# A change to a kernel

A Trainium2 kernel in Tile. Each change is traced through the code before it is run; then its result is given, and at the end why.

## The inputs

From the reference program:

~~~python
D_MODEL = 1024
BATCH = 1
SEQ = 256
DEPTH = 1
GRID_W = 64
CTX_LEN = 256
D_MIX = D_MODEL
D_FOURIER = D_MIX // 4
FOURIER_GROUPS = 4
D_FG = D_FOURIER // FOURIER_GROUPS
HEAD_DIM = 64
NA_HEADS = (D_MIX // 2) // HEAD_DIM
D_NA = NA_HEADS * HEAD_DIM
D_CONV = D_MIX - D_FOURIER - D_NA
CONV_WIDTH = 3
D_IN_PROJ = D_FOURIER + 3 * D_NA + 3 * D_CONV
NA_KH = 8
NA_KW = 16
NA_QB = 16
NA_KB = 32
N_GROUPS = 4
EXPERTS_PER_GROUP = 8
N_EXPERTS = N_GROUPS * EXPERTS_PER_GROUP
TOP_K = 2
D_EXPERT = 512
EPS = 1e-6
NEG_INF = -1e30
kernel_name = "hybrid_fourier_natten_shortconv_hmoe_dit"
_drawn_inputs = setup_inputs
def setup_inputs(seed: int = 0) -> dict:
    key = jax.random.key(seed)
    ks = jax.random.split(key, 24)
    d = D_MODEL
    nrm = lambda k, shape, s: jax.random.normal(k, shape, jnp.float32) * s
    return {
        "x": nrm(ks[0], (BATCH, SEQ, d), 1.0),
        "c": nrm(ks[1], (BATCH, d), 1.0),
        "ctx": nrm(ks[2], (BATCH, CTX_LEN, d), 1.0),
        "c_ctx": nrm(ks[3], (d,), 1.0),
        "w_ada": nrm(ks[4], (DEPTH, d, 6 * d), 0.5 * d ** -0.5),
        "b_ada": nrm(ks[5], (DEPTH, 6 * d), 0.02),
        "norm1": 1.0 + nrm(ks[6], (DEPTH, d), 0.05),
        "norm2": 1.0 + nrm(ks[7], (DEPTH, d), 0.05),
        "w_in": nrm(ks[8], (DEPTH, d, D_IN_PROJ), d ** -0.5),
        "w_fourier": nrm(ks[9], (DEPTH, D_FOURIER, D_FOURIER), D_FOURIER ** -0.5),
        "w_conv": nrm(ks[10], (DEPTH, CONV_WIDTH, D_CONV), CONV_WIDTH ** -0.5),
        "rpb": nrm(ks[11], (DEPTH, NA_HEADS, 2 * NA_KH - 1, 2 * NA_KW - 1), 0.1),
        "w_out": nrm(ks[12], (DEPTH, D_MIX, d), D_MIX ** -0.5),
        "w_rg": nrm(ks[13], (DEPTH, d, N_GROUPS), d ** -0.5),
        "b_rg": nrm(ks[14], (DEPTH, N_GROUPS), 0.01),
        "w_re": nrm(ks[15], (DEPTH, d, N_EXPERTS), d ** -0.5),
        "b_re": nrm(ks[16], (DEPTH, N_EXPERTS), 0.01),
        "w_gate": nrm(ks[17], (DEPTH, N_EXPERTS, d, D_EXPERT), d ** -0.5),
        "w_up": nrm(ks[18], (DEPTH, N_EXPERTS, d, D_EXPERT), d ** -0.5),
        "w_down": nrm(ks[19], (DEPTH, N_EXPERTS, D_EXPERT, d), D_EXPERT ** -0.5),
        "norm_final": 1.0 + nrm(ks[20], (d,), 0.05),
    }
def setup_inputs(seed=0):
    import zlib
    import numpy as np
    out = dict(_drawn_inputs(seed))
    spreads = {}
    factors = {'norm2': 2.891, 'rpb': 8.0, 'b_rg': 8.0, 'b_re': 5.854}
    for name, (base, spread) in spreads.items():
        noise = np.random.default_rng([zlib.crc32(name.encode()), seed]).standard_normal(out[name].shape)
        drawn = base * np.exp(spread * noise) if base else spread * noise
        out[name] = __import__('jax').numpy.asarray(drawn.astype(out[name].dtype))
    for name, factor in factors.items():
        out[name] = (out[name] * factor).astype(out[name].dtype)
    return out
~~~

## The kernel

This version passes the check below. Parts that the changes do not touch are left out, as marked.

~~~python
import math
from contextlib import ExitStack
import numpy as np
import concourse.bass as bass
import concourse.tile as tile
from concourse import mybir
from concourse.masks import make_identity
from concourse._compat import with_exitstack
F32 = mybir.dt.float32
F32R = mybir.dt.float32r
BF16 = mybir.dt.bfloat16
I32 = mybir.dt.int32
U32 = mybir.dt.uint32
AF = mybir.ActivationFunctionType
OP = mybir.AluOpType
AX = mybir.AxisListType
PSUM = bass.MemoryType.PSUM
P = 128
D = 1024
SEQ = 256
NJ = D // P
HEADS = 8
DH = 64
GW = 64
ROWS = SEQ // GW
# ... lines 26 to 31 left out
NEG = -1e30
# ... lines 33 to 36 left out
CA = {}
_n = 0
for _name, _w in (("c", 8), ("cc", 8), ("n1", 8), ("b1", 16), ("mask", 64), ("g8", 128), ("rp", 56),
                  ("n2", 8), ("b2", 16), ("nf", 8), ("conv", 6), ("br", 40), ("wr", 320)):
    CA[_name] = slice(_n, _n + _w)
    _n += _w
CA_W = _n
CB = {}
_n = 0
for _name, _w in (("dft", 512), ("bd", 256), ("wf", 512)):
    CB[_name] = slice(_n, _n + _w)
    _n += _w
CB_W = _n
@with_exitstack
def tile_kernel(ctx: ExitStack, tc: tile.TileContext, x, cx, small_a, small_b, b_g1, b_g2, w_ada, w_in, w_out, w_gu, w_dn, out):
    nc = tc.nc
    PE, DVE, ACT, POOL, SP = nc.tensor, nc.vector, nc.scalar, nc.gpsimd, nc.sync
    ctx.enter_context(tc.manual_schedule())
    keep = ctx.enter_context(tc.tile_pool(name="keep", bufs=1, side="left"))
    slabs = ctx.enter_context(tc.tile_pool(name="slabs", bufs=1, side="left"))
    pro = ctx.enter_context(ExitStack())
    pp = pro.enter_context(tc.tile_pool(name="pre", bufs=1, side="right"))
    ps = pro.enter_context(tc.tile_pool(name="ps", bufs=1, space=PSUM))
    def bank(shape=(P, 512)):
        return ps.tile(list(shape), F32, name="b", tag="b", bufs=8)
    def blk(i, n=P):
        return slice(i * n, (i + 1) * n)
    live = set()
    more = []
    def take(name, dt=F32):
        if more and more[-1] is None:
            more[-1] = name
            return more[0].tile([P, 4096], dt, name=name, tag="slab", bufs=1)
        assert len(live) < NSLAB, sorted(live)
        live.add(name)
        return slabs.tile([P, 4096], dt, name=name, tag="slab", bufs=NSLAB)
    def hold(name, dt=F32):
        t = take(name, dt)
        POOL.tensor_copy(t[:, 0:1], zero)
        return t
    queue = []
# ... lines 78 to 85 stand in the diff
    queue.reverse()
    loaded = {}
    spare = [0]
    def pump():
        while queue:
# ... lines 91 to 97 stand in the diff
            queue.pop()
            if kind == "ctx":
                for t in range(2):
                    SP.dma_start(cs[:, t, :], src[blk(t), :])
            elif piece:
# ... lines 103 to 109 stand in the diff
                    SP.dma_start(v[0][:, q, :, a:b], v[1][:, q, :, a:b])
            elif kind == "gu1" and i == NE - 1:
                v = [w.rearrange("p (s j f) -> p s j f", s=2, j=4) for w in (loaded[kind, i], src)]
                for j in range(4):
                    SP.dma_start(v[0][:, :, j, :], v[1][:, :, j, :])
            else:
                SP.dma_start(loaded[kind, i], src)
    def drop(*names):
        for n in names:
            if more and more[-1] == n:
                more[-1] = None
            else:
                live.remove(n)
    xs = keep.tile([P, 2, D], F32, name="xs")
    sa = keep.tile([P, CA_W], F32, name="sa")
    rg = sa[:, 0:256]
    SP.dma_start(sa, small_a)
    for t in range(2):
        SP.dma_start(xs[:, t, :], x[blk(t), :])
    slab_c = take("c")
    cs = slab_c[:, 0:2048].rearrange("p (t f) -> p t f", t=2)
# ... lines 131 to 139 stand in the diff
    r1 = ct.rearrange("p m n -> p (m n)")
    bq = slab_g[:, 3332:3844]
    for q in range(2):
        ACT.dma_start(bq[32 * q:32 * q + 1, :], b_g1[q:q + 1])
    slab_a = take("a")
    bt = slab_a[:, 0:3072].rearrange("p (h r c) -> p h r c", h=HEADS, r=6)
    qt = slab_a[:, 3072:4096].rearrange("p (m n) -> p m n", m=4)
    rq = [slab_a[:, 3072 + 128 * i:3200 + 128 * i] for i in range(2)]
    ut = take("u").rearrange("p (j n) -> p j n", j=NJ)
    uhl = [take("uh", F32R).rearrange("p (j n) -> p j n", j=NJ), take("ul", F32R).rearrange("p (j n) -> p j n", j=NJ)]
    acc = pp.tile([P, 2048], F32, name="acc")
    pump()
    ident = keep.tile([P, P], F32, name="ident")
    make_identity(nc, ident)
    ones = keep.tile([P, P], F32, name="ones")
    DVE.memset(ones, 1.0)
    onesb = keep.tile([P, P], BF16, name="onesb")
    DVE.memset(onesb, 1.0)
    cst = keep.tile([P, 8], F32, name="cst")
    eps, zero, rr, most = cst[:, 0:1], cst[:, 1:2], cst[:, 2:4], cst[:, 4:5]
    DVE.memset(eps, EPS)
    DVE.memset(zero, 0.0)
    DVE.memset(sct, 0.0)
    io_i = acc[:, 0:P].bitcast(I32)
    POOL.iota(io_i, pattern=[[1, P]], base=0, channel_multiplier=-1)
    iota_e = keep.tile([P, NE], F32, name="iota_e")
    POOL.iota(iota_e, pattern=[[1, NE]], base=0, channel_multiplier=0, allow_small_or_imprecise_dtypes=True)
    iota_r = keep.tile([P, CAP], F32, name="iota_r")
    POOL.tensor_scalar(iota_r, iota_e[:, 0:CAP], -OFF, None, op0=OP.add)
    trib = keep.tile([P, P], BF16, name="trib")
    POOL.tensor_scalar(trib, io_i, 0.0, None, op0=OP.is_gt)
    def inv_rms(dst, ss):
        ACT.activation(dst, ss, AF.Sqrt, bias=eps, scale=1.0 / D)
        DVE.reciprocal(dst, dst)
    def normalise(src):
        for s in range(2):
            st = pp.tile([P, 2], F32, name="st", bufs=2)
            ACT.activation(xnb[s], src[:, s, :], AF.Square, accum_out=st[:, 0:1])
            inv_rms(st[:, 1:2], st[:, 0:1])
            DVE.tensor_scalar(xnb[s], src[:, s, :], st[:, 1:2], None, op0=OP.mult)
    def transposed(n0):
        for s in range(2):
            for h in range(2):
                pt = bank((P, 4, P))
                for j in range(4):
                    PE.transpose(pt[:, j, :], xnb[s][:, blk(4 * h + j)], ident)
                (ACT.copy if h else DVE.tensor_copy)(ut[:, 4 * h:4 * h + 4, n0 + s * P:n0 + (s + 1) * P], pt)
    ACT.activation(sct[:, :, 0], sa[:, CA["c"]], AF.Silu)
    ACT.activation(sct[:, :, 1], sa[:, CA["cc"]], AF.Silu)
    scx = keep.tile([P, NJ], F32, name="scx")
    DVE.tensor_copy(scx, sct[:, :, 0])
    normalise(xs)
    transposed(0)
    g8 = slab_a[0:96, 3328:3392].bitcast(BF16)
    DVE.tensor_copy(g8, sa[0:96, CA["g8"]])
    rp = sa[0:96, CA["rp"]]
    rpb3 = slab_a[0:96, 3392:3420].bitcast(BF16)
    rh = slab_a[0:96, 3420:3448].bitcast(BF16)
    rt = slab_a[0:96, 3448:3504]
    DVE.tensor_copy(rpb3[0:32], rp[0:32])
    for i in (1, 2):
        s = slice(32 * i, 32 * i + 32)
        DVE.tensor_copy(rh[s], rp[s])
        DVE.tensor_tensor(rt[s], rp[s], rh[s], OP.subtract)
        if i == 1:
            DVE.tensor_copy(rpb3[s], rt[s])
        else:
            DVE.tensor_copy(rh[s], rt[s])
            DVE.tensor_tensor(rpb3[s], rt[s], rh[s], OP.subtract)
    def band(g):
        pb = bank((64, 8, 64))
        for i in range(8):
            ck = 8 * g + i
# ... lines 213 to 223 stand in the diff
            for q in range(4):
                PE.matmul(pa[blk(q, 32), 0:128], sct[:, j, :], w[:, j, blk(q)], start=(j == 0), stop=(j == NJ - 1))
        drop(f"ada0_{t}")
    def columns(r, n, pick):
        pt = bank((P, n // P, P))
        for cb in range(n // P):
# ... lines 230 to 239 stand in the diff
    def first_rows(c):
        pa = bank()
        ada_pe(c, pa)
        pump()
        ACT.copy(rq[c % 2], pa[:, 0:128])
    def first_columns(c):
        js = blk(c, 2)
        columns(rq[c % 2], 128, lambda v: DVE.tensor_tensor(m1[:, :, :, js], v[:, 0:2, :, 0].rearrange("p s (k c) -> p s k c", k=2),
                                                               b1[:, None, :, js].to_broadcast([P, 2, 2, 2]), OP.add))
        n1 = sa[:, CA["n1"]][:, js]
        DVE.scalar_tensor_tensor(a1[:, :, js], a1[:, :, js], 1.0, n1[:, None, :].to_broadcast([P, 2, 2]), op0=OP.add, op1=OP.mult)
    def modulate(s, *js):
        n = slice(s * SEQ, (s + 1) * SEQ)
        for j in js:
            u = ut[:, j, n]
            DVE.tensor_scalar(u, u, a1[:, s, j:j + 1], sh1[:, s, j:j + 1], op0=OP.mult, op1=OP.add)
            ACT.copy(uhl[0][:, j, n], u)
        for j in js:
            DVE.tensor_tensor(uhl[1][:, j, n], ut[:, j, n], uhl[0][:, j, n].bitcast(F32), OP.subtract)
    pieces = [("ada1", t, 2 * t + jj, h) for t in range(4) for jj in range(2) for h in range(2)]
    pieces += [("ada2", t, 4 * (t % 2) + jj, 0) for t in range(3) for jj in range(4)]
    def sums(n):
        for _ in range(n):
            kind, t, j, h = pieces.pop(0)
            k = 2 if kind == "ada1" else 4
            w = loaded[kind, t].rearrange("p (j f) -> p j f", j=k)[:, j % k, blk(h, D)]
            a = acc[:, blk(h, D)] if kind == "ada1" else acc2
            if j == 0:
                DVE.tensor_scalar(a, w, scx[:, j:j + 1], None, op0=OP.mult)
            else:
                DVE.scalar_tensor_tensor(a, w, scx[:, j:j + 1], a, op0=OP.mult, op1=OP.add)
            if j % k == k - 1 and (h == 1 or kind == "ada2"):
                drop(f"{kind}_{t}")
# ... lines 273 to 283 stand in the diff
    split = {}
    def ahead(n):
        while len(split) <= min(n, len(chunks) - 1):
            kind, i, c = chunks[len(split)]
            src = loaded[kind, i][:, blk(c, 1024)]
            ws = pp.tile([P, 2, 1024], F32R, name="ws", tag="ws", bufs=3)
            ACT.copy(ws[:, 0], src)
            DVE.tensor_tensor(ws[:, 1], src, ws[:, 0].bitcast(F32), OP.subtract)
            split[kind, i, c] = ws
            if c == 3:
                drop(f"{kind}_{i}")
                pump()
    def project(i, c, outs, mid=None):
        ahead(min(chunks.index(("in", i, c)) + 1, 19))
        ws = split["in", i, c].rearrange("p s (j f) -> p s j f", j=2)
        for jj in range(2):
            j = 2 * c + jj
            for parts in outs:
                for m, (po, cols, toks, wst) in enumerate(parts):
                    for n, (a, b) in enumerate(TERMS):
                        wv, uv = ws[:, a if wst else b, jj, cols], uhl[b if wst else a][:, j, toks]
                        PE.matmul(po, wv if wst else uv, uv if wst else wv, start=(j == 0 and m == 0 and n == 0),
                                  stop=(j == NJ - 1 and m == len(parts) - 1 and n == 2))
            if mid and jj == 0:
                mid()
    XT, ALL = slice(0, SEQ), slice(0, 512)
    ahead(0)
    first_rows(0)
    first_columns(0)
    modulate(0, 0, 1)
    normalise(cs)
    pf, pg = bank((P, 2, SEQ)), bank((P, 2, SEQ))
    fgb = [[(pf[:, t, :], XT, blk(t), False) for t in range(2)], [(pg[:, m, :], blk(2 + m), XT, True) for m in range(2)]]
    pk = [bank() for m in range(4)]
    keys = [[(pk[m], blk(m), ALL, True)] for m in range(4)]
    for c in range(4):
        project(0, c, fgb)
        if c == 0:
            transposed(SEQ)
            drop("c")
            pump()
        modulate(1, 2 * c, 2 * c + 1)
        if c < 3:
            first_rows(c + 1)
        def mid():
            first_columns(c + 1)
            modulate(0, 2 * c + 2, 2 * c + 3)
            band(2 * c)
            band(2 * c + 1)
        def last():
            band(6)
            band(7)
        if c == 3:
            drop("u")
            DVE.tensor_copy(ft, pf)
            ACT.copy(gbt, pg)
            slab_kv = hold("kv")
            spare[0] = 0
            pump()
        if c == 1:
            spare[0] = 1
        project(1, c, keys, mid if c < 3 else last)
    def mixed(j, src):
        ACT.copy(cat[:, 0, j, :], src)
        DVE.tensor_tensor(cat[:, 1, j, :], src, cat[:, 0, j, :].bitcast(F32), OP.subtract)
    kt = slab_kv[:, 0:2048].rearrange("p (m n) -> p m n", m=4)
# ... lines 350 to 423 stand in the diff
            for hh in range(2):
                h = 2 * m + hh
# ... lines 426 to 435 stand in the diff
        first, last = i == 20, i == 27
        ws = split["out", n // 4, n % 4].rearrange("p s (h f) -> p s h f", h=2)
        for t in ts:
            for h in range(2):
                if first:
# ... lines 441 to 540 stand in the diff
    ACT.activation(rr, zero.to_broadcast([P, 2]), AF.Sqrt)
    lg = keep.tile([P, 2, 8 + NE], F32, name="lg")
    gl, le = lg[:, :, 0:8], lg[:, :, 8:]
    ss = keep.tile([P, 4], F32, name="ss")
    junk = pp.tile([P, 2, D], F32, name="junk", tag="ws", bufs=3)
    mg = keep.tile([P, 2, 8], F32, name="mg")
    ig = keep.tile([P, 2, 8], U32, name="ig")
    sm = keep.tile([P, 2, 16], F32, name="sm")
    ng = keep.tile([P, 2, NG], F32, name="ng")
    me = keep.tile([P, 2, 8], F32, name="me")
    ie = keep.tile([P, 2, 8], U32, name="ie")
    oh = keep.tile([P, 2, 2, NE], F32, name="oh")
    msk = keep.tile([P, 2, NE], BF16, name="msk")
    cmb = keep.tile([P, 2, NE], F32, name="cmb")
    rk = keep.tile([P, 2, NE], F32, name="rk")
# ... lines 556 to 562 stand in the diff
            (DVE.tensor_copy if h else ACT.copy)(x1t[:, 4 * h:4 * h + 4, blk(t)], pt)
        for h in range(2):
            ACT.activation(junk[:, t, blk(h, 512)], xs[:, t, blk(h, 512)], AF.Square, accum_out=ss[:, 2 * t + h:2 * t + h + 1])
        DVE.tensor_tensor(rr[:, t:t + 1], ss[:, 2 * t:2 * t + 1], ss[:, 2 * t + 1:2 * t + 2], OP.add)
        inv_rms(rr[:, t:t + 1], rr[:, t:t + 1])
    pls = {}
    def logits(t):
        pl = pls[t] = bank((P, 40))
        for j in range(NJ):
            PE.matmul(pl, x1t[:, j, blk(t)], wr[:, j, :], start=(j == 0), stop=(j == NJ - 1))
    def route(t):
        lv = le[:, t, :].rearrange("p (g e) -> p g e", g=NG)
        return [lambda: DVE.scalar_tensor_tensor(lg[:, t, :], pls[t], rr[:, t:t + 1], lb, op0=OP.mult, op1=OP.add),
                lambda: DVE.max(mg[:, t, :], gl[:, t, :]),
                lambda: DVE.max_index(ig[:, t, :], mg[:, t, :], gl[:, t, :]),
                lambda: DVE.tensor_tensor(ng[:, t, :], iota_e[:, 0:NG], ig[:, t, 0:1].to_broadcast([P, NG]), OP.not_equal),
                lambda: DVE.scalar_tensor_tensor(lv, ng[:, t, :, None].to_broadcast([P, NG, EPG]), NEG, lv, op0=OP.mult, op1=OP.add),
                lambda: DVE.max(me[:, t, :], le[:, t, :]),
                lambda: DVE.max_index(ie[:, t, :], me[:, t, :], le[:, t, :]),
                lambda: DVE.tensor_tensor(oh[:, t], iota_e[:, None, :].to_broadcast([P, 2, NE]), ie[:, t, 0:2, None].to_broadcast([P, 2, NE]), OP.is_equal),
                lambda: DVE.tensor_tensor(msk[:, t, :], oh[:, t, 0, :], oh[:, t, 1, :], OP.add)]
    drop("kv", "f")
    pump()
    mix(6, (0,))
    mix(7, (0,))
    mix(5, (1,))
    x1(0)
    mix(6, (1,))
    logits(0)
    mix(7, (1,))
    drop("cat")
    pump()
    r0, r1 = route(0), route(1)
    for f in r0[:4]:
        f()
    x1(1)
    for f in r0[4:]:
        f()
    logits(1)
    def onehot(g, st, *ts):
        for t in ts or (slice(0, 2),):
            r = rk[:, t, 4 * g:4 * g + 4]
            n = list(st[:, t].shape)
            DVE.tensor_tensor(st[:, t], r[..., None].to_broadcast(n), iota_r[:, None, :].to_broadcast(n) if len(n) == 3 else
                              iota_r[:, None, None, :].to_broadcast(n), OP.is_equal)
        return st
    fsr = keep.tile([P, 2, 4, CAP], F32, name="fsr")
    def place(t, p):
        return [lambda: DVE.scalar_tensor_tensor(rk[:, t, :], msk[:, t, :], -OFF, p, op0=OP.mult, op1=OP.add),
                lambda: onehot(0, fsr, t),
                lambda: DVE.tensor_scalar(fsr[:, t], fsr[:, t], rr[:, t:t + 1], None, op0=OP.mult)]
    pr = [bank((P, NE)) for _ in range(3)]
    PE.matmul(pr[0], trib, msk[:, 0, :], start=True, stop=True)
    p0 = place(0, pr[0])
    for i, f in enumerate(r1):
# ... lines 618 to 625 left out
    DVE.tensor_reduce(most, pr[2], axis=AX.X, op=OP.max)
    over = keep.tile([P, 1], I32, name="over")
    DVE.tensor_scalar(over, most, float(CAP), None, op0=OP.is_gt)
    ge = keep.tile([P, 2, NG], F32, name="ge")
    for t in range(2):
        DVE.tensor_scalar(sm[:, t, 1:2], mg[:, t, 0:1], -1.0, None, op0=OP.mult)
        ACT.activation(ge[:, t, :], gl[:, t, 0:4], AF.Exp, bias=sm[:, t, 1:2], scale=1.0, accum_out=sm[:, t, 2:3])
    DVE.tensor_tensor(sm[:, :, 6:7], me[:, :, 1:2], me[:, :, 0:1], OP.subtract)
    ACT.activation(sm[:, :, 7:8], sm[:, :, 6:7], AF.Exp)
    DVE.tensor_scalar(sm[:, :, 8:9], sm[:, :, 7:8], 1.0, None, op0=OP.add)
    DVE.tensor_tensor(sm[:, :, 8:9], sm[:, :, 8:9], sm[:, :, 2:3], OP.mult)
    DVE.reciprocal(sm[:, :, 10:11], sm[:, :, 8:9])
    DVE.tensor_tensor(sm[:, :, 11:12], sm[:, :, 10:11], sm[:, :, 7:8], OP.mult)
    DVE.tensor_tensor(oh, oh, sm[:, :, 10:12, None].to_broadcast([P, 2, 2, NE]), OP.mult)
    DVE.tensor_tensor(cmb, oh[:, :, 0, :], oh[:, :, 1, :], OP.add)
    pro.close()
    more += [ctx.enter_context(tc.tile_pool(name="more", bufs=1, side="right")), None]
    pump()
    mo = ctx.enter_context(tc.tile_pool(name="mo", bufs=1, side="right", reuse_waits="tile"))
    pm = ctx.enter_context(tc.tile_pool(name="pm", bufs=1, space=PSUM))
    def mbank(shape=(P, 512), tag="b"):
        return pm.tile(list(shape), F32, name="m", tag=tag, bufs={"b": 7, "f": 1}[tag])
# ... lines 648 to 650 left out
    def group(g):
# ... lines 652 to 654 left out
        if g:
            DVE.tensor_tensor(sr, st, rr[:, :, None, None].to_broadcast([P, 2, 4, CAP]), OP.mult)
        xg = mo.tile([P, NJ, P], F32, name="xg", tag="xg")
        for h in range(2):
            pg = mbank((P, 4, P))
            for j in range(4):
                jj = 4 * h + j
                for t in range(2):
                    PE.matmul(pg[:, j, :], xs[:, t, jj * P:(jj + 1) * P], sr[:, t], start=(t == 0), stop=(t == 1))
            for j in range(4):
                jj = 4 * h + j
                if j % 2:
                    ACT.activation(xg[:, jj, :], pg[:, j, :], AF.Identity, bias=sh2[:, 0, jj:jj + 1], scale=a2[:, 0, jj:jj + 1])
                else:
                    DVE.tensor_scalar(xg[:, jj, :], pg[:, j, :], a2[:, 0, jj:jj + 1], sh2[:, 0, jj:jj + 1], op0=OP.mult, op1=OP.add)
        sw = mo.tile([P, 2, 4, CAP], F32, name="sw", tag="sw")
        POOL.tensor_tensor(sw, st, cmb[:, :, 4 * g:4 * g + 4, None].to_broadcast([P, 2, 4, CAP]), OP.mult)
        pg = mbank((P, 2, P))
        for t in range(2):
            PE.transpose(pg[:, t, :], sw[:, t], ident)
        sl = mo.tile([P, 2, P], F32, name="sl", tag="sl")
        ACT.copy(sl, pg)
        yg = mo.tile([P, D], F32, name="yg", tag="yg")
# ... lines 678 to 683 left out
    def hidden(e, fill={}, work=None):
        g, i = divmod(e, 4)
        xg = state[g][0]
        wgu = [loaded[f"gu{h}", e].rearrange("p (s j f) -> p s j f", s=2, j=4) for h in range(2)]
        pg = mbank((P, 2, P))
        for j in range(NJ):
            for q in range(4):
                PE.matmul(pg[32 * q:32 * q + 32], xg[:, j, CAP * i:CAP * (i + 1)], wgu[j // 4][:, :, j % 4, q * P:(q + 1) * P],
                          start=(j == 0), stop=(j == NJ - 1))
            if j % 4 == 3:
                drop(f"gu{j // 4}_{e}")
                pump()
            for k in fill.get(j, ()):
                work(k)
        sg = mo.tile([P, P], F32, name="sg", tag="sg", bufs=2)
        ACT.activation(sg, pg[:, 0, :], AF.Silu)
        hh = mo.tile([P, P], F32, name="hh", bufs=2)
        DVE.tensor_tensor(hh, pg[:, 1, :], sg, OP.mult)
        pt = mbank((P, P))
        PE.transpose(pt, hh, ident)
        ht = mo.tile([P, P], F32, name="ht", bufs=2)
        DVE.tensor_copy(ht, pt)
        return ht
    def project_down(e, ht, yg, i):
        wdn = loaded["dn", e].rearrange("p (q k f) -> p q k f", q=4, k=4)
# ... lines 709 to 712 left out
        drop(f"dn_{e}")
        pump()
        for q in range(4):
            dst, src = yg[32 * i:32 * i + 32, blk(q, 256)], pd[32 * q:32 * q + 32, :]
            if e >= NE - 4:
                DVE.tensor_tensor(dst, src, g2b[32 * i:32 * i + 32, blk(q, 256)], OP.mult)
            else:
                (ACT.copy if q % 2 else DVE.tensor_copy)(dst, src)
# ... lines 721 to 724 left out
    def gain_rows():
        for h in range(2):
            pb = mbank((P, 4, P))
            for j in range(4):
                PE.matmul(pb[:, j, :], sa[:, CA["nf"]][:, 4 * h + j:4 * h + j + 1].to_broadcast([P, P]), ident, start=True, stop=True)
            ACT.copy(nfb[:, blk(h, 512)], pb)
    def gate_rows():
        for q in range(4):
            pb = mbank((P, 256))
            PE.matmul(pb, ones[32 * q:32 * q + 1, :], rg[32 * q:32 * q + 1, :], start=True, stop=True)
            ACT.copy(g2b[:, blk(q, 256)], pb)
    def overflow():
        late = mo.tile([P, 2, NE], F32, name="late")
        DVE.scalar_tensor_tensor(late, rk, CAP - OFF - 0.5, cmb, op0=OP.is_gt, op1=OP.mult)
        for t in range(2):
            xt = mo.tile([P, D], F32, name="xt", tag="yg")
            DVE.tensor_scalar(xt, xs[:, t, :], rr[:, t:t + 1], None, op0=OP.mult)
            xf = mo.tile([P, NJ, P], F32, name="xf", tag="xg")
            for j in range(NJ):
                pt = mbank((P, P), "f")
                PE.transpose(pt, xt[:, blk(j)], ident)
                DVE.tensor_scalar(xf[:, j, :], pt, a2[:, 0, j:j + 1], sh2[:, 0, j:j + 1], op0=OP.mult, op1=OP.add)
            for e in range(NE):
                gu = w_gu[e].rearrange("h p (s j f) -> p h s j f", s=2, j=4)
                dn = w_dn[e].rearrange("p (q k f) -> p q k f", q=4, k=4)
                for k in range(4):
                    pg = mbank((P, 2, P), "f")
                    for s in range(2):
                        w = mo.tile([P, NJ, P], F32, name="fw", tag="yg")
                        for h in range(2):
                            POOL.dma_start(w[:, 4 * h:4 * h + 4, :], gu[:, h, s, :, blk(k)])
# ... lines 756 to 784 left out
    junk, sl1 = fin[:, 2 * D:2 * D + 512], fin[:, 2 * D + 512:2 * D + 768].rearrange("p (t n) -> p t n", t=2)
# ... lines 786 to 788 left out
    for t in range(2):
        for h in range(2):
            hs = blk(h, 512)
            DVE.tensor_tensor(junk, yp[2 * t + h], g2b[:, hs], OP.mult)
            DVE.tensor_tensor(xs[:, t, hs], xs[:, t, hs], junk, OP.add)
    py = {}
# ... lines 795 to 826 left out
    def add(q, a, b):
# ... lines 828 to 868 left out
def _constants():
    n = np.arange(SEQ)
    th = 2.0 * np.pi * ((n[:, None] * n[None, :]) % SEQ) / SEQ
    dft = np.concatenate([np.cos(th)[:, 0:129], np.sin(th)[:, 1:128]], axis=1).reshape(2, P, 256).transpose(1, 0, 2).reshape(P, 512)
    m = np.arange(64)
    ph = 2.0 * np.pi * ((m[:, None] * m[None, :]) % 64) / 64
    scale = 1.0 / math.sqrt(SEQ * 64)
    bd = np.zeros((P, 2, P))
    for i in range(2):
        s = slice(64 * i, 64 * i + 64)
        bd[s, 0, s] = np.cos(ph) * scale
        bd[s, 1, s] = -np.sin(ph) * scale
# ... lines 881 to 883 left out
    mask = np.tile(np.where(valid, 0.0, NEG), (2, 1))
# ... lines 885 to 892 left out
def kernel(**inputs):
# ... lines 894 to 898 left out
    dft, bd, mask, g8 = _constants()
# ... lines 900 to 902 left out
    a2 = wa[:, 4096:6144].reshape(2, 4, P, 2, 1024).transpose(3, 0, 2, 1, 4).reshape(4, P, 4096)
    w_ada = np.concatenate([a0, a1, a2])
    wi = a["w_in"][0].reshape(NJ, P, 2560).transpose(1, 0, 2)
    groups = [np.r_[0:256, 1792:2048], np.r_[768:1280], np.r_[256:768], np.r_[1280:1792], np.r_[2048:2560]]
    w_in = np.stack([wi[:, :, g].reshape(P, 4096) for g in groups])
# ... lines 908 to 911 left out
    sa = np.zeros((P, CA_W), np.float32)
# ... lines 913 to 943 left out
~~~

## The check

Each version is built for the chip and then run in the instruction-level simulator with its race detector on. The run must end, and the outputs must be finite and agree with the reference within bounds. A version can fail by a data race, a semaphore race, a deadlock, NaN or inf, wrong values, a read of memory that it has not written, or a refusal by the build. The simulator fills memory that was never written with NaN and refuses most reads of bytes that still belong to an earlier tile. Tile gives a tile its slot at its first write; tiles of one tag take their slots in the order in which the code first writes them, while other ready work may be reordered; a deadlock over slots is found when the kernel is built. The race detector takes semaphore waits and drains, with what follows from them, as order. Queue order serves between TensorE's matmuls and transposes, except in the row-tile case below; on another engine it does not order a compute instruction's write after an earlier compute instruction's read, whatever the distance. It also counts as data races, when nothing orders them, two engines on one PSUM bank and 32-partition quadrant, reads included; two matmuls from different row tiles of one tiling mode into one bank and quadrant; and two Pool instructions in which different Q7 cores both read or both write the same 16 partitions, the cores being counted from each operand's start partition. A wait on an engine's compute instruction covers its earlier compute instructions. Most reads of SBUF or PSUM bytes last written under another tensor's name are refused, padding included.

## Change 1, to the kernel above

~~~diff
--- before.py
+++ after.py
@@ -78,8 +78,8 @@
     for c in range(4):
         queue += [("ada0", c, w_ada[c]), ("in", 0, c)] + ([("ctx", 0, cx)] if c == 0 else []) + [("in", 1, c)]
     first = [("ada1", t, w_ada[4 + t]) for t in range(4)]
-    queue += [("in", 3, w_in[3])] + first[0:2] + [("in", 2, w_in[2]), first[2], ("in", 4, w_in[4]), first[3]]
-    queue += [("small", 0, small_b)] + [("ada2", t, w_ada[8 + t]) for t in range(2)]
+    queue += [("in", 3, w_in[3]), ("small", 0, small_b)] + first[0:2] + [("in", 2, w_in[2]), first[2], ("in", 4, w_in[4]), first[3]]
+    queue += [("g2", 0, b_g2)] + [("ada2", t, w_ada[8 + t]) for t in range(2)]
     queue += [("out", 0, w_out[0])] + [("ada2", t, w_ada[8 + t]) for t in range(2, 4)] + [("out", 1, w_out[1])]
     for e in range(NE):
         queue += [("gu0", e, w_gu[e, 0]), ("gu1", e, w_gu[e, 1]), ("dn", e, w_dn[e])]
@@ -91,7 +91,7 @@
             kind, i, src = queue[-1]
             piece = kind == "in" and i < 2
             name = "f" if kind == "small" else f"{kind}_{i}"
-            if not (kind == "ctx" or name in live):
+            if not (kind in ("ctx", "g2") or name in live):
                 if NSLAB - len(live) <= spare[0] and (not more or more[-1]):
                     return
                 loaded[kind, i] = take(name)
@@ -103,7 +103,8 @@
                 SP.dma_start(loaded[kind, i][:, blk(src, 1024)], w_in[i][:, blk(src, 1024)])
             elif kind == "small":
                 SP.dma_start(loaded[kind, i][:, 0:CB_W], src)
-                SP.dma_start(rg[0:P:32, :], b_g2)
+            elif kind == "g2":
+                SP.dma_start(rg[0:P:32, :], src)
             elif kind == "dn" and i == NE - 1:
                 v = [w.rearrange("p (q k f) -> p q k f", q=4, k=4) for w in (loaded[kind, i], src)]
                 for q, a, b in PIECES:
@@ -131,9 +132,7 @@
     xnb = [slab_c[:, 2048:3072], slab_c[:, 3072:4096]]
     slab_g = take("g")
     ft = slab_g[:, 0:512].rearrange("p (t f) -> p t f", t=2)
-    tmp = slab_g[:, 0:512].rearrange("p (m n) -> p m n", m=2)
     gbt = slab_g[:, 512:1024].rearrange("p (m n) -> p m n", m=2)
-    g1b = slab_g[:, 1024:2048]
     cp = slab_g[:, 2048:2564].rearrange("p (m n) -> p m n", m=2)
     ct = slab_g[:, 2564:3076].rearrange("p (m n) -> p m n", m=2)
     sct = slab_g[:, 3076:3332].rearrange("p (j m) -> p j m", j=NJ)
@@ -213,11 +212,9 @@
             PE.matmul(pb[:, i, 0:56], g8[:, 63 - ck:127 - ck], rpb3, start=True, stop=True)
         src = pb[:, :, 0:56].rearrange("p c (h r) -> p h r c", r=7)
         for rl in range(2):
-            for hh in range(2):
-                hs = slice(4 * hh, 4 * hh + 4)
-                mk = sa[64 * rl:64 * rl + 64, CA["mask"]][:, 8 * g:8 * g + 8]
-                DVE.tensor_tensor(bt[64 * rl:64 * rl + 64, hs, :, 8 * g:8 * g + 8], src[:, hs, 1 - rl:7 - rl, :],
-                                  mk[:, None, None, :].to_broadcast([64, 4, 6, 8]), OP.add)
+            mk = sa[64 * rl:64 * rl + 64, CA["mask"]][:, 8 * g:8 * g + 8]
+            DVE.tensor_tensor(bt[64 * rl:64 * rl + 64, :, :, 8 * g:8 * g + 8], src[:, :, 1 - rl:7 - rl, :],
+                              mk[:, None, None, :].to_broadcast([64, HEADS, 6, 8]), OP.add)
     def ada_pe(t, pa):
         w = loaded["ada0", t].rearrange("p (j f) -> p j f", j=NJ)
         for j in range(NJ):
@@ -230,10 +227,10 @@
             PE.transpose(pt[:, cb, :], r[:, cb * P:(cb + 1) * P], ident)
         pick(pt.rearrange("p c (q r) -> p r q c", q=4))
     def spread(r, dst):
-        for q in range(2):
-            pb = bank()
+        for q in range(4):
+            pb = bank((P, 256))
             PE.matmul(pb, ones[32 * q:32 * q + 1, :], r[32 * q:32 * q + 1, :], start=True, stop=True)
-            ACT.copy(dst[:, blk(q, 512)], pb)
+            ACT.copy(dst[:, blk(q, 256)], pb)
     m1 = slab_a[:, 3504:3536].rearrange("p (s k j) -> p s k j", s=2, k=2)
     b1 = sa[:, CA["b1"]].rearrange("p (k j) -> p k j", k=2)
     sh1, a1 = m1[:, :, 0, :], m1[:, :, 1, :]
@@ -273,11 +270,11 @@
                 pump()
     def sum_rows(a, n, bias=False):
         pa = bank()
-        if bias:
-            for q in range(2):
-                PE.matmul(pa[blk(q, 32), :], ones[32 * q:32 * q + 1, 0:32], bq[32 * q:32 * q + 1, :], start=True, stop=False)
         for q in range(4):
-            PE.matmul(pa[blk(q, 32), 0:n], ones[:, 0:32], a[:, blk(q, n)], start=(not bias or q > 1), stop=True)
+            if bias:
+                r = slice(32 * (q // 2), 32 * (q // 2) + 1)
+                PE.matmul(pa[blk(q, 32), 0:n], ones[r, 0:32], bq[r, blk(q % 2, n)], start=True, stop=False)
+            PE.matmul(pa[blk(q, 32), 0:n], ones[:, 0:32], a[:, blk(q, n)], start=not bias, stop=True)
         return pa
     TERMS = ((0, 0), (0, 1), (1, 0))
     chunks = [("in", i, c) for c in range(4) for i in (0, 1)] + [("in", i, c) for i in (3, 2, 4) for c in range(4)] + [("out", n // 4, n % 4) for n in range(NJ)]
@@ -350,74 +347,97 @@
     vt = slab_kv[:, 2048:4096].rearrange("p (m n) -> p m n", m=4)
     for m in range(4):
         ACT.copy(kt[:, m, :], pk[m])
+    slab_f = loaded["small", 0]
+    dft = slab_f[:, CB["dft"]].rearrange("p (t f) -> p t f", t=2)
+    bd = slab_f[:, CB["bd"]].rearrange("p (s f) -> p s f", s=2)
+    wf = slab_f[:, CB["wf"]].rearrange("p (m f) -> p m f", m=2)
+    w12 = slab_f[:, 1280:2304].rearrange("p (s m f) -> p s m f", s=2, m=2)
+    at = slab_f[:, 512:1024].rearrange("p (m f) -> p m f", m=2)
+    vo = slab_f[:, 1024:1280].rearrange("p (m f) -> p m f", m=2)
+    rg1 = slab_f[:, 2048:2304]
+    acc2 = slab_f[:, 2304:3328]
+    g1b = acc2
+    r2 = slab_f[:, 3328:3584]
+    yf = slab_f[:, 3584:4096].rearrange("p (m f) -> p m f", m=2)
+    pt2 = [slab_f[:, blk(i, 1024)].rearrange("p (k n) -> p k n", k=4) for i in range(2)]
+    def channels():
+        for s in range(2):
+            pj = bank((P, 2, 256))
+            for m in range(2):
+                PE.matmul(pj[:, m, :], bd[:, s, :], wf[:, m, :], start=True, stop=True)
+            ACT.copy(w12[:, s], pj)
+    def positions():
+        for m in range(2):
+            pj = bank((P, SEQ))
+            for t in range(2):
+                PE.matmul(pj, ft[:, t, blk(m)], dft[:, t, :], start=(t == 0), stop=(t == 1))
+            ACT.copy(at[:, m, :], pj)
+    def fourier():
+        ev, od = slice(0, 129), slice(129, 256)
+        for o in range(2):
+            pj = bank((P, SEQ))
+            for n, (m, s, c) in enumerate(((0, 0, ev), (1, 0, ev), (0, 1, od), (1, 1, od))):
+                PE.matmul(pj[:, c], w12[:, s, m, blk(o)], at[:, m, c], start=(n == 0), stop=(n == 3))
+            y, v = yf[:, o, :], vo[:, o, 0:127]
+            ACT.copy(v, pj[:, od])
+            ACT.copy(y[:, ev], pj[:, ev])
+            DVE.tensor_tensor(y[:, od], pj[:, 127:0:-1], v[:, ::-1], OP.subtract)
+            DVE.tensor_tensor(y[:, 1:128], pj[:, 1:128], v, OP.add)
     pv_ = [bank() for t in range(4)]
     vals = [[(pv_[t], ALL, blk(t), False)] for t in range(4)]
-    for c in range(4):
-        project(3, c, vals)
-        sums(3)
+    project(3, 0, vals)
+    sums(2)
+    project(3, 1, vals)
+    sums(2)
+    channels()
+    positions()
+    project(3, 2, vals)
+    sums(3)
+    fourier()
+    project(3, 3, vals)
+    sums(3)
     for t in range(4):
         ACT.copy(vt[:, t, :], pv_[t])
     pq = [bank((P, 2, SEQ)) for m in range(2)]
     quer = [[(pq[i][:, m, :], blk(2 * i + m), XT, True) for m in range(2)] for i in range(2)]
     for c in range(4):
         project(2, c, quer)
-        sums(1)
+        sums(2 if c < 2 else 1)
     for m in range(2):
-        ACT.copy(qt[:, 2 * m:2 * m + 2, :], pq[m])
-    pc, ph = bank((P, 2, SEQ)), bank((P, 2, SEQ))
-    slab_f = loaded["small", 0]
-    acc2 = slab_f[:, 2304:3328]
-    conv = [[(pj[:, m, :], blk(2 * i + m), XT, True) for m in range(2)] for i, pj in enumerate((pc, ph))]
-    project(4, 0, conv)
-    sums(2)
-    spare[0] = 1
-    pump()
-    project(4, 1, conv)
-    ACT.copy(r1, sum_rows(acc, 512, True))
-    sums(2)
-    project(4, 2, conv)
-    spread(r1, g1b)
-    sh2 = keep.tile([P, 1, NJ], F32, name="sh2")
-    a2 = keep.tile([P, 1, NJ], F32, name="a2")
-    columns(r1, 512, lambda v: DVE.tensor_tensor(sh2.rearrange("p o (q c) -> p (o q) c", q=2), v[:, 0, 2:4, :],
-                                               sa[:, CA["b2"]][:, 0:8].rearrange("p (q c) -> p q c", q=2), OP.add))
-    project(4, 3, conv)
-    sums(4)
-    drop("uh", "ul")
-    cat = hold("cat", F32R).rearrange("p (s j n) -> p s j n", s=2, j=NJ)
-    spare[0] = 0
-    pump()
+        (ACT.copy if m else DVE.tensor_copy)(qt[:, 2 * m:2 * m + 2, :], pq[m])
     pb2 = [acc[:, blk(i, 1024)].rearrange("p (t n) -> p t n", t=2) for i in range(2)]
     mxs = pp.tile([P, 8, 4], F32, name="mx")
-    def scores(*hs):
-        ms = {}
+    def stats(h, t):
+        return mxs[:, 2 * (h % 4) + t, :]
+    def scores(m):
         sc = {}
         for t in range(2):
-            for h in hs:
-                m, o = h // 2, DH * (h % 2)
-                sc[h, t] = bank()
-                PE.matmul(sc[h, t], qt[o:o + DH, m, blk(t)], kt[o:o + DH, m, :], start=True, stop=True)
+            for hh in range(2):
+                o = DH * hh
+                sc[t, hh] = bank()
+                PE.matmul(sc[t, hh], qt[o:o + DH, m, blk(t)], kt[o:o + DH, m, :], start=True, stop=True)
         for t in range(2):
-            for h in hs:
-                p, s = pb2[h % 2][:, t, :], sc[h, t]
-                mx = ms[h, t] = mxs[:, 2 * (h % 4) + t, :]
+            for hh in range(2):
+                h = 2 * m + hh
+                p, s, mx = pb2[hh][:, t, :], sc[t, hh], stats(h, t)
                 j0 = 2 - 2 * t
                 DVE.tensor_tensor_reduce(p[:, 0:256].rearrange("p (r c) -> p r c", r=4), s[:, 0:256].rearrange("p (r c) -> p r c", r=4),
                                          bt[:, h, j0:j0 + 4, :], -0.125, 3.0e38, OP.add, OP.min, mx[:, 0:1])
                 DVE.tensor_tensor_reduce(p[:, 256:512], s[:, 256:512], zero.to_broadcast([P, 256]), -0.125, mx[:, 0:1], OP.add, OP.min, mx[:, 1:2])
                 ACT.activation(p, p, AF.Exp, bias=mx[:, 1:2], scale=-1.0, accum_out=mx[:, 2:3])
+    def shares(m):
         for t in range(2):
-            for h in hs:
-                p, mx = pb2[h % 2][:, t, :], ms[h, t]
+            for hh in range(2):
+                p, mx = pb2[hh][:, t, :], stats(2 * m + hh, t)
                 DVE.reciprocal(mx[:, 3:4], mx[:, 2:3])
-                DVE.tensor_scalar(p, p, mx[:, 3:4], None, op0=OP.mult)
-    def ptrans(*hs):
-        for h in hs:
-            for t in range(2):
+                ACT.activation(p, p, AF.Copy, scale=mx[:, 3:4])
+    def ptrans(m):
+        for t in range(2):
+            for hh in range(2):
                 pt = bank((P, 4, P))
                 for k in range(4):
-                    PE.transpose(pt[:, k, :], pb2[h % 2][:, t, blk(k)], ident)
-                ACT.copy(pt2[h % 2][:, :, blk(t)], pt)
+                    PE.transpose(pt[:, k, :], pb2[hh][:, t, blk(k)], ident)
+                (ACT.copy if hh else DVE.tensor_copy)(pt2[hh][:, :, blk(t)], pt)
     def pv(m):
         po = bank((P, SEQ))
         for k in range(4):
@@ -426,10 +446,6 @@
                 PE.matmul(po[blk(hh, DH), :], vt[:, k, blk(h, DH)], pt2[hh][:, k, :], start=(k == 0), stop=(k == 3))
         mixed(2 + m, po)
     yo = {}
-    def fold(i):
-        for c in range(4):
-            w = loaded["out", i][:, blk(c, D)]
-            POOL.tensor_tensor(w, w, g1b, OP.mult)
     def mix(n, ts=(0, 1)):
         i = chunks.index(("out", n // 4, n % 4))
         ahead(i + 1)
@@ -441,100 +457,93 @@
                     yo[t, h] = bank()
                 for k, (a, b) in enumerate(TERMS):
                     PE.matmul(yo[t, h], cat[:, a, MIX[n], blk(t)], ws[:, b, h, :], start=(first and k == 0), stop=(last and k == 2))
-    dft = slab_f[:, CB["dft"]].rearrange("p (t f) -> p t f", t=2)
-    bd = slab_f[:, CB["bd"]].rearrange("p (s f) -> p s f", s=2)
-    wf = slab_f[:, CB["wf"]].rearrange("p (m f) -> p m f", m=2)
-    w12 = slab_f[:, 1280:2304].rearrange("p (s m f) -> p s m f", s=2, m=2)
-    fr = pp.tile([P, 2048], F32, name="fr", tag="ws", bufs=3)
-    at, yf = [fr[:, 512 * i:512 * (i + 1)].rearrange("p (m f) -> p m f", m=2) for i in range(2)]
-    vo = fr[:, 1024:1280].rearrange("p (m f) -> p m f", m=2)
-    pt2 = [slab_f[:, blk(i, 1024)].rearrange("p (k n) -> p k n", k=4) for i in range(2)]
-    scores(0, 1)
-    r2 = slab_f[:, 3328:3584]
+    def convolve():
+        wc = sa[:, CA["conv"]]
+        ACT.copy(ct, pc)
+        DVE.memset(cp[:, :, 0:SEQ + 2:SEQ + 1], 0.0)
+        DVE.tensor_tensor(cp[:, :, 1:SEQ + 1], ph, ct, OP.mult)
+        for m in range(2):
+            z = ct[:, m, :]
+            DVE.tensor_scalar(z, cp[:, m, 0:SEQ], wc[:, m:m + 1], None, op0=OP.mult)
+            for i in (1, 2):
+                DVE.scalar_tensor_tensor(z, cp[:, m, i:SEQ + i], wc[:, 2 * i + m:2 * i + m + 1], z, op0=OP.mult, op1=OP.add)
+            DVE.tensor_tensor(z, z, gbt[:, m, :], OP.mult)
+    pc, ph = bank((P, 2, SEQ)), bank((P, 2, SEQ))
+    conv = [[(pj[:, m, :], blk(2 * i + m), XT, True) for m in range(2)] for i, pj in enumerate((pc, ph))]
+    sh2 = keep.tile([P, 1, NJ], F32, name="sh2")
+    a2 = keep.tile([P, 1, NJ], F32, name="a2")
+    project(4, 0, conv)
+    ACT.copy(rg1, sum_rows(acc[:, 0:D], 256, True)[:, 0:256])
+    ACT.copy(r1[:, 0:256], sum_rows(acc[:, D:2 * D], 256)[:, 0:256])
+    ahead(chunks.index(("in", 4, 2)))
+    scores(0)
+    project(4, 1, conv)
+    columns(r1[:, 0:256], 256, lambda v: DVE.tensor_tensor(sh2.rearrange("p o (q c) -> p (o q) c", q=4), v[:, 0, :, :],
+                                                           sa[:, CA["b2"]][:, 0:8].rearrange("p (q c) -> p q c", q=4), OP.add))
+    shares(0)
+    sums(2)
+    project(4, 2, conv)
+    sums(2)
+    ptrans(0)
+    scores(1)
+    project(4, 3, conv)
+    drop("uh", "ul")
+    cat = hold("cat", F32R).rearrange("p (s j n) -> p s j n", s=2, j=NJ)
+    pump()
+    convolve()
+    shares(1)
+    ahead(20)
+    pv(0)
+    sums(2)
+    ptrans(1)
+    sums(2)
+    scores(2)
+    for o in range(2):
+        mixed(o, yf[:, o, :])
+    for m in range(2):
+        mixed(6 + m, ct[:, m, :])
+    drop("g")
+    pump()
     ACT.copy(r2, sum_rows(acc2, 256)[:, 0:256])
-    fold(0)
-    wc = sa[:, CA["conv"]]
-    ACT.copy(ct, pc)
-    DVE.memset(cp[:, :, 0:SEQ + 2:SEQ + 1], 0.0)
-    DVE.tensor_tensor(cp[:, :, 1:SEQ + 1], ph, ct, OP.mult)
-    for s in range(2):
-        pj = bank((P, 2, 256))
-        for m in range(2):
-            PE.matmul(pj[:, m, :], bd[:, s, :], wf[:, m, :], start=True, stop=True)
-        ACT.copy(w12[:, s], pj)
-    for m in range(2):
-        pj = bank((P, SEQ))
-        for t in range(2):
-            PE.matmul(pj, ft[:, t, blk(m)], dft[:, t, :], start=(t == 0), stop=(t == 1))
-        ACT.copy(at[:, m, :], pj)
-    for m in range(2):
-        z, y = ct[:, m, :], tmp[:, m, :]
-        POOL.tensor_scalar(z, cp[:, m, 0:SEQ], wc[:, m:m + 1], None, op0=OP.mult)
-        for i in (1, 2):
-            POOL.tensor_scalar(y, cp[:, m, i:SEQ + i], wc[:, 2 * i + m:2 * i + m + 1], None, op0=OP.mult)
-            POOL.tensor_tensor(z, z, y, OP.add)
-        POOL.tensor_tensor(z, z, gbt[:, m, :], OP.mult)
-    fold(1)
     pa = bank((P, 256))
     w = loaded["ada2", 3].rearrange("p (j f) -> p j f", j=4)
     for jj in range(4):
         for q in range(4):
             PE.matmul(pa[blk(q, 32), :], scx[:, 4 + jj:5 + jj].to_broadcast([P, 32]), w[:, jj, blk(q, 256)], start=(jj == 0), stop=(jj == 3))
     drop("ada2_3")
+    ahead(21)
+    pv(1)
+    shares(2)
+    DVE.tensor_tensor(rg, pa, rg, OP.add)
     sums(2)
-    DVE.tensor_tensor(rg, pa, rg, OP.add)
-    ahead(20)
-    ev, od = slice(0, 129), slice(129, 256)
-    for o in range(2):
-        pj = bank((P, SEQ))
-        for n, (m, s, c) in enumerate(((0, 0, ev), (1, 0, ev), (0, 1, od), (1, 1, od))):
-            PE.matmul(pj[:, c], w12[:, s, m, blk(o)], at[:, m, c], start=(n == 0), stop=(n == 3))
-        y, v = yf[:, o, :], vo[:, o, 0:127]
-        ACT.copy(v, pj[:, od])
-        ACT.copy(y[:, ev], pj[:, ev])
-        DVE.tensor_tensor(y[:, od], pj[:, 127:0:-1], v[:, ::-1], OP.subtract)
-        DVE.tensor_tensor(y[:, 1:128], pj[:, 1:128], v, OP.add)
-        mixed(o, y)
+    mix(0)
+    ptrans(2)
     sums(2)
-    ptrans(0, 1)
-    ahead(21)
-    scores(2, 3)
-    mix(0)
-    pv(0)
-    DVE.tensor_tensor(rg, sum_rows(acc2, 256)[:, 0:256], rg, OP.add)
-    mix(1)
-    ahead(23)
-    ptrans(2, 3)
-    for m in range(2):
-        mixed(6 + m, ct[:, m, :])
-    drop("g")
-    pump()
-    scores(4, 5)
-    mix(2)
+    scores(3)
     wr = sa[:, CA["wr"]].rearrange("p (j f) -> p j f", j=NJ)
     pl = bank((P, 40))
     for j in range(NJ):
         PE.matmul(pl[0:1, :], sh2[:, 0, j:j + 1], wr[:, j, :], start=(j == 0), stop=(j == NJ - 1))
     lb = keep.tile([P, 40], F32, name="lb")
-    pv(1)
+    mix(1)
     DVE.tensor_tensor(sa[0:1, CA["br"]], sa[0:1, CA["br"]], pl[0:1, :], OP.add)
+    columns(r2, 256, lambda v: DVE.tensor_tensor(a2.rearrange("p o (q c) -> p (o q) c", q=4), v[:, 0, :, :],
+                                               sa[:, CA["b2"]][:, 8:16].rearrange("p (q c) -> p q c", q=4), OP.add))
     pl = bank((P, 40))
     PE.matmul(pl, ones[0:1, :], sa[0:1, CA["br"]], start=True, stop=True)
+    pv(2)
+    shares(3)
     DVE.tensor_copy(lb, pl)
-    columns(r2, 256, lambda v: DVE.tensor_tensor(a2.rearrange("p o (q c) -> p (o q) c", q=4), v[:, 0, :, :],
-                                               sa[:, CA["b2"]][:, 8:16].rearrange("p (q c) -> p q c", q=4), OP.add))
     DVE.scalar_tensor_tensor(a2[:, 0, :], a2[:, 0, :], 1.0, sa[:, CA["n2"]], op0=OP.add, op1=OP.mult)
     DVE.tensor_tensor(wr, wr, a2[:, 0, :, None].to_broadcast([P, NJ, 40]), OP.mult)
-    ahead(25)
-    ptrans(4, 5)
-    scores(6, 7)
+    DVE.tensor_tensor(rg, sum_rows(acc2, 256)[:, 0:256], rg, OP.add)
+    spread(rg1, g1b)
     drop("a")
     pump()
+    mix(2)
+    ptrans(3)
     mix(3)
     mix(4)
-    ahead(27)
-    pv(2)
-    ptrans(6, 7)
     mix(5, (0,))
     pv(3)
     x1t = acc.rearrange("p (j n) -> p j n", j=NJ)
@@ -556,7 +565,8 @@
     def x1(t):
         for h in range(2):
             hs = blk(h, 512)
-            DVE.tensor_tensor(xs[:, t, hs], yo[t, h], xs[:, t, hs], OP.add)
+            DVE.tensor_tensor(junk[:, t, hs], yo[t, h], g1b[:, hs], OP.mult)
+            DVE.tensor_tensor(xs[:, t, hs], junk[:, t, hs], xs[:, t, hs], OP.add)
             pt = bank((P, 4, P))
             for j in range(4):
                 PE.transpose(pt[:, j, :], xs[:, t, blk(4 * h + j)], ident)
~~~

### Trace

1. Hunks in order.
   - Queue: `small` moves forward and `("g2", 0, b_g2)` becomes its own entry (DMA into `rg`, no slab).
   - `tmp` and the old `g1b` leave slab g.
   - `band` uses one DVE op over 8 heads.
   - `spread` makes four 256-column pieces.
   - `sum_rows` takes its bias per quadrant.
   - The Fourier work moves to the values phase, inside slab f, with `rg1` and `g1b = acc2` there.
   - Attention is split into `scores/shares/ptrans/pv`. The convolution moves to DVE. `fold` goes, and `x1` multiplies by `g1b`.

2. Band. The output is [64, 8, 6, 8]. The source strides are h 7, r 1, c 64, and the mask is broadcast. That is three free dims, as with 4 heads, with one PSUM input and one bank (8·64·4 = 2048 bytes). The written range is the union of the two old halves. Legal.

3. `sum_rows(acc[:, 0:D], 256, True)`. q=0 takes bias row 0, columns 0:256; q=1 row 0, 256:512; q=2 row 32, 0:256; q=3 row 32, 256:512. `b_g1` is two rows of 512, so this matches columns 256q. Each quadrant gets one K=1 matmul with start, then one K=128 matmul without it. Start clears bits per bank and quadrant, so quadrants do not disturb each other. Could two row tiles of one mode meet in a quadrant? Only one K=1 matmul reaches each, and the K=128 one is another mode. Closed.

4. Columns of sh2. `r1[:, 0:256]` holds quadrant q = columns 256q, giving j = 2q + c. The target rearranges with q=4, c=2 and takes bias `b2` 0:8. Consistent. `spread(rg1, g1b)` reads row 32q and writes `blk(q, 256)`: right.

5. Slab f layout: dft 0:512, bd 512:768, wf 768:1280, w12 1280:2304, at 512:1024, vo 1024:1280, rg1 2048:2304, acc2 2304:3328, r2 3328:3584, yf 3584:4096, pt2 0:2048. `at` covers bd and part of wf, but `channels()` precedes `positions()`. `vo` covers wf after its use. rg1 covers the tail of w12 after `fourier()`. `ptrans(0)` writes pt2 after `fourier()`, and pt2 stops where rg1 begins. One tile holds all of it, so Tile orders these reads and writes.

6. Sums. There are 16 ada1 and 12 ada2 pieces. Values phase: 2+2+3+3 = 10; queries: 2+2+1+1 = 6, total 16, so acc is complete before `sum_rows(acc...)`. Two pairs of `sums(2)` in and around project 4 finish ada2_0 at 20 (before project(4,3)). The next two finish ada2_1 at 24, before `ACT.copy(r2, ...)`. The last two finish ada2_2 at 28, before the final `sum_rows(acc2, 256)` into `rg`. Only then does `spread` overwrite acc2. Closed.

7. Is each slab loaded when named? NSLAB stands in left-out lines. Six named slabs plus ada0_0, in_0, in_1 suggest 9, which is used as a trial value.
   - After `hold("kv")`: g, a, uh, ul, in_3, f, ada1_0, kv, ada1_1; f is present at `loaded["small", 0]`.
   - Middle: ada1_0's drop brings in_2, in_3's brings ada1_2, ada1_1's brings in_4, and ada1_2's brings ada1_3 and the g2 DMA.
   - Then in_2's drop brings ada2_0, ada1_3's ada2_1, in_4's out_0, ada2_0's ada2_2. After uh and ul go, cat and ada2_3 enter. ada2_1's drop brings out_1.
   `ahead(20)` finds out_0, the PE sum finds ada2_3, and `mix(3)` finds out_1. No missing key on this count.

8. g2 writes rows 0, 32, 64, 96 of sa columns 0:256, which hold mask and g8. The last `band(7)` runs in `project(1, 3, ...)`, and g2 is issued in the query phase. The later operands (conv, b2, n2, nf, br, wr) lie above 256. Closed.

9. Attention buffers. `scores(m)` overwrites pb2; `ptrans(m-1)` comes before it for m = 1, 2, 3. `ptrans(m)` overwrites pt2; `pv(0)`, `pv(1)`, `pv(2)` precede `ptrans(1)`, `(2)`, `(3)`. `shares(m)` precedes `ptrans(m)` each time. Stats alternate by m parity, and `shares(0)` precedes `scores(2)`. pb2 lies in acc, whose row sums precede `scores(0)`. `ACT.activation(p, p, AF.Copy, scale=mx[:, 3:4])` has a [P, 1] scale, which the Trainium skill's ScalarE page allows an ACTIVATE.

10. PSUM slots. pc and ph plus four scores banks make 6. Later four yo banks plus `scores(3)`'s four make 8. The next `pl` needs a scores bank freed by DVE and ACT reads, which do not need `pl`. `ptrans(2)` is already ahead of pb2's rewriting. No cycle.

11. ws slots, 3. `ahead(18)` with 16 and 17 held fills three. Chunk 19 waits for 16, done in `project(4, 0)`. At the end 25, 26, 27 are held. junk is first written in `x1(0)` by DVE, after `mix(5, (1,))` frees 25. No deadlock here.

12. mix inputs. MIX is left out. The old order had cat 0, 1 before `mix(0)`, `pv(0)` and 6, 7 before `mix(2)`, `pv(1)` before `mix(3)`, `pv(2)` before `mix(5)`. The new order supplies each at least as early relative to the same mix.

13. Convolution. `columns(r1...)` reads ct before `ACT.copy(ct, pc)`. cp columns 0 and 257 are zeroed and 1:257 written. z is rewritten after cp has taken ct. `mixed(6 + m, ct...)` precedes `drop("g")`. The arithmetic matches the removed Pool form.

14. `drop("kv", "f")` precedes `x1`, which now reads `g1b` in slab f. Can a weight load overwrite it? drop is only Python bookkeeping; Tile releases a tile after all its accessors, `x1(1)` included, so the load waits. Does that wait close a cycle? After the drop four loads are queued: two at once, one at out_1's drop, one at cat's. kv, out_1 and cat give three slots, and the fourth load waits for f. x1 needs yo, xs, g1b, a ws slot and a PSUM bank, nothing later on SP; all out weights were issued earlier. The SP wait therefore ends.

15. Values: removing the scaling of w_out by g1b and multiplying yo by `g1b[:, hs]` is the same product, now outside the sum. DVE reads one PSUM input and one SBUF input.

16. Weighing. No printed line gives a certain fault. The riskiest access is `g1b` in `x1` after f's drop, closed by `DVE.tensor_tensor(junk[:, t, hs], yo[t, h], g1b[:, hs], OP.mult)` itself being an accessor that holds back f's release. Residual doubt lies in that late release becoming a slot deadlock at build, and in the unseen NSLAB. The forecast is a pass.

Verdict before the run: it passes the check (chance of passing: 75 in 100).

### Result

The version passed the check. It also gave the right result on a Trainium2 chip.

## Why change 1 passed

A near version failed with a data race:

~~~text
PsumBankConflict: PSUM bank conflict (core 0): PE WRITE(b_1507) and the earlier PE WRITE(b_1507) both use PSUM bank 0, partitions 0-31, and nothing orders them: the earlier instruction is PE instruction #950 and engine PE is only synchronized with PE instructions through #936. PSUM collision: two Tensor Engine matmuls from different row tiles (stationary operands at SBUF partitions 0 and 32, tiling mode 32x128) write the same PSUM bank quadrant (partitions 0-127 and 0-127) without ordering. The PE array runs different row tiles of one tiling mode concurrently; on trn2 this is NRT error 1004 (PSUM_COLLISION) at 4 or more fp32 columns per matmul and silently wrong sums at 1-2 columns.
[cut]
~~~

From that version to this one:

~~~diff
--- before.py
+++ after.py
@@ -228,10 +228,8 @@
         pick(pt.rearrange("p c (q r) -> p r q c", q=4))
     def spread(r, dst):
-        for h in range(2):
-            pb = bank((P, 2, 256))
-            for k in range(2):
-                q = 2 * h + k
-                PE.matmul(pb[:, k, :], ones[32 * q:32 * q + 1, :], r[32 * q:32 * q + 1, :], start=True, stop=True)
-            ACT.copy(dst[:, blk(h, 512)], pb)
+        for q in range(4):
+            pb = bank((P, 256))
+            PE.matmul(pb, ones[32 * q:32 * q + 1, :], r[32 * q:32 * q + 1, :], start=True, stop=True)
+            ACT.copy(dst[:, blk(q, 256)], pb)
     m1 = slab_a[:, 3504:3536].rearrange("p (s k j) -> p s k j", s=2, k=2)
     b1 = sa[:, CA["b1"]].rearrange("p (k j) -> p k j", k=2)
~~~

The easiest place to break is `spread`. Its source becomes four rows, 0, 32, 64 and 96, of 256 columns each. A [P, 256] fp32 result fills only half of a 2 KiB PSUM bank, so packing two results into one bank is tempting.

The near version did that: `pb = bank((P, 2, 256))` took `q = 2 * h + k` for k 0 and 1. The first pair has K=1 operands at partitions 0 and 32, and both write all 128 partitions of one bank. Disjoint columns do not help. The message states the rule: matmuls from different row tiles of one tiling mode (32x128 here) run concurrently and may not write one bank and quadrant unordered. It names stationary partitions 0 and 32, and the lines that differ are all in `spread`, so the pair is its q=0 and q=1. The skill page on PSUM agrees, with error 1004 at four or more columns; here there are 256. The near version on a chip is not run.

In the passing version `pb = bank((P, 256))` stands inside `for q in range(4)`. Each call makes its own tile in one of the eight one-bank slots, so no two row tiles write one bank unordered: a bank is reused only after its `ACT.copy`. `sum_rows` is safe too: each quadrant receives one K=1 matmul, and its K=128 matmul is in another tiling mode.

The trace in hindsight. The forecast was right, but the deciding risk was only half covered. Step 3 asked the row-tile question for `sum_rows` and answered it correctly. Step 4 looked at `spread` for row and column indices only, and step 16 put the main risk at `g1b` in `x1`.

One detail of step 10 is false and harmless: only the `DVE.tensor_tensor_reduce` calls read a scores bank, since `ACT.activation(p, p, AF.Exp, ...)` reads `p` in SBUF, so DVE alone frees it. Recounted: 10 + 6 = 16 ada1 pieces, then 20, 24 and 28; chunk 18 is `("in", 4, 2)`, chunk 20 the first of `out`.

Steps 7, 8 and 14 lean on a trial NSLAB of 9, whose value is left out; step 12 compares with the old order, so it holds whatever the unseen MIX is. The pass settles the open doubt of step 16: no slot deadlock arises from the late release of f.

To carry over. When a change cuts K=1 broadcast matmuls into pieces that no longer fill a bank, check that pieces whose stationary rows start at different multiples of 32 do not write one PSUM bank and quadrant unordered, even at disjoint columns.
